# A change to a kernel

A Trainium2 kernel in Tile for eight cores. Each change is traced through the code before it is run; then its result is given, and at the end why.

## The inputs

From the reference program:

~~~python
D_MODEL = 1024
BATCH = 1
SEQ = 512
DEPTH = 2
GRID_W = 64
CTX_LEN = 256
HEAD_DIM = 64
N_Q_HEADS = 8
N_KV_HEADS = 2
GQA_GROUP = N_Q_HEADS // N_KV_HEADS
Q_W = N_Q_HEADS * HEAD_DIM
KV_W = N_KV_HEADS * HEAD_DIM
F_GROUPS = 8
F_GROUP_DIM = 64
F_W = F_GROUPS * F_GROUP_DIM
HYB_IN = Q_W + 2 * KV_W + F_W
HYB_OUT = Q_W + F_W
ROPE_HALF = HEAD_DIM // 2
ROPE_THETA = 10000.0
Q_BLOCK = 128
CONV_DIM = D_MODEL
CONV_WIDTH = 31
FFN_DIM = 2816
FFN_CONV_WIDTH = 3
N_EVEN = (DEPTH + 1) // 2
N_ODD = DEPTH // 2
NORM_EPS = 1e-6
LN_EPS = 1e-5
kernel_name = "hybrid_fourier_gqa_conformer_dit"
_drawn_inputs = setup_float32
def setup_float32(seed: int = 0) -> dict:
    key = jax.random.key(0)
    ks = jax.random.split(key, 32)
    D = D_MODEL
    nrm = lambda k, shape, s: jax.random.normal(k, shape, jnp.float32) * s
    return {
        "x": nrm(ks[0], (BATCH, SEQ, D), 1.0),
        "c": nrm(ks[1], (BATCH, D), 1.0),
        "ctx": nrm(ks[2], (BATCH, CTX_LEN, D), 1.0),
        "c_ctx": nrm(ks[3], (D,), 1.0),
        "w_ada": nrm(ks[4], (DEPTH, D, 6 * D), D ** -0.5),
        "b_ada": nrm(ks[5], (DEPTH, 6 * D), 0.02),
        "g_mix": 1.0 + nrm(ks[6], (DEPTH, D), 0.02),
        "g_ffn": 1.0 + nrm(ks[7], (DEPTH, D), 0.02),
        "w_in_hyb": nrm(ks[8], (N_EVEN, D, HYB_IN), D ** -0.5),
        "q_gain": 1.0 + nrm(ks[9], (N_EVEN, HEAD_DIM), 0.02),
        "k_gain": 1.0 + nrm(ks[10], (N_EVEN, HEAD_DIM), 0.02),
        "w_out_hyb": nrm(ks[11], (N_EVEN, HYB_OUT, D), HYB_OUT ** -0.5),
        "w_pw1": nrm(ks[12], (N_ODD, D, 2 * CONV_DIM), D ** -0.5),
        "b_pw1": nrm(ks[13], (N_ODD, 2 * CONV_DIM), 0.02),
        "w_cdw": nrm(ks[14], (N_ODD, CONV_WIDTH, CONV_DIM), CONV_WIDTH ** -0.5),
        "b_cdw": nrm(ks[15], (N_ODD, CONV_DIM), 0.02),
        "ln_g": 1.0 + nrm(ks[16], (N_ODD, CONV_DIM), 0.02),
        "ln_b": nrm(ks[17], (N_ODD, CONV_DIM), 0.02),
        "w_pw2": nrm(ks[18], (N_ODD, CONV_DIM, D), CONV_DIM ** -0.5),
        "b_pw2": nrm(ks[19], (N_ODD, D), 0.02),
        "w_up": nrm(ks[20], (DEPTH, D, 2 * FFN_DIM), D ** -0.5),
        "w_fdw": nrm(ks[21], (DEPTH, FFN_CONV_WIDTH, 2 * FFN_DIM), FFN_CONV_WIDTH ** -0.5),
        "b_fdw": nrm(ks[22], (DEPTH, 2 * FFN_DIM), 0.02),
        "w_down": nrm(ks[23], (DEPTH, FFN_DIM, D), FFN_DIM ** -0.5),
    }
def setup_float32(seed=0):
    import zlib
    import numpy as np
    out = dict(_drawn_inputs(seed))
    spreads = {}
    factors = {'ctx': 3.195,
     'g_mix': 5.769,
     'g_ffn': 2.938,
     'q_gain': 8.0,
     'k_gain': 8.0,
     'b_pw1': 25.416,
     'b_cdw': 24.659,
     'ln_g': 43.594,
     'ln_b': 45.8,
     'b_pw2': 28.682,
     'b_fdw': 3.673}
    for name, (base, spread) in spreads.items():
        noise = np.random.default_rng([zlib.crc32(name.encode()), seed]).standard_normal(out[name].shape)
        drawn = base * np.exp(spread * noise) if base else spread * noise
        out[name] = __import__('jax').numpy.asarray(drawn.astype(out[name].dtype))
    for name, factor in factors.items():
        out[name] = (out[name] * factor).astype(out[name].dtype)
    return out
def setup_inputs():
    return {k: jnp.asarray(v).astype(jnp.bfloat16) for k, v in setup_float32(0).items()}
~~~

## The kernel

This version passes the check below. Parts that the changes do not touch are left out, as marked.

~~~python
import contextlib
import math
import numpy as np
import ml_dtypes
from concourse import mybir, bass
F32 = mybir.dt.float32
F32R = mybir.dt.float32r
BF = mybir.dt.bfloat16
ACT = mybir.ActivationFunctionType
ALU = mybir.AluOpType
AX = mybir.AxisListType
ENG = mybir.EngineType
G = [list(range(8))]
CN = [(0, 1), (1, 3), (3, 5), (5, 8)]
CR = [(0, 2), (2, 4), (4, 6), (6, 7), (7, 8)]
def input_shard_spec():
    return {}
def _rope_tables():
    inv = 1.0 / (10000.0 ** (np.arange(0, 32, 2, dtype=np.float32) / 32))
    inv = np.concatenate([inv, inv])
    row = inv[:, None] * np.arange(8, dtype=np.float32)[None]
    col = inv[:, None] * np.arange(64, dtype=np.float32)[None]
    t = np.concatenate([np.tile(row, (4, 1)), np.tile(col, (4, 1))], 1)
    return np.concatenate([np.cos(t), np.sin(t)], 1).astype(np.float32)
def _rot_t():
    r = np.zeros((128, 128), np.float32)
    for h in range(4):
        b = 32 * h
        for m in range(16):
            r[b + m, b + m + 16] = -1.0
            r[b + 16 + m, b + m] = 1.0
    return np.ascontiguousarray(r.T)
def kernel(tc, ins, outs):
# ... lines 34 to 36 left out
    v, s, g, pe = nc.vector, nc.scalar, nc.gpsimd, nc.tensor
    tabd = nc.inline_tensor(_rope_tables(), name="tabd")
    n = np.arange(512)
    c512 = np.cos(2 * np.pi * np.outer(n, n) / 512) / np.sqrt(512)
    s512 = -np.sin(2 * np.pi * np.outer(n, n) / 512) / np.sqrt(512)
    fcs = nc.inline_tensor(np.concatenate([c512, s512], 1).astype(ml_dtypes.bfloat16), name="fcs")
    m = np.arange(64)
    c64 = np.concatenate([np.cos(2 * np.pi * np.outer(m, m) / 64) / 8, np.sin(2 * np.pi * np.outer(m, m) / 64) / 8], 1)
    bo = np.zeros((128, 128)); bo[:64, :64] = 1; bo[64:, 64:] = 1
    i2 = np.tile(np.eye(32), (4, 2))
    bfc = nc.inline_tensor(np.concatenate([np.eye(128), np.concatenate([c64, c64], 0), bo, i2, _rot_t()], 1).astype(ml_dtypes.bfloat16), name="bfc")
    def gate_on(inst, on):
        tc.add_manual_dep(inst.ins, on.ins.name, mybir.DependencyInfo(mybir.DependencyClass.Sync, mybir.DependencyReason.DATA), reason="gate")
        return inst
    with contextlib.ExitStack() as stack:
        stack.enter_context(tc.manual_schedule(engines={ENG.PE, ENG.Activation, ENG.DVE, ENG.SP}))
        pool = stack.enter_context(tc.sbuf_pool(name="sb", bufs=1))
        stack_a = contextlib.ExitStack()
        pool_a = stack_a.enter_context(tc.sbuf_pool(name="sba", bufs=1))
        def T(shape, dt, name, tag=None):
            return pool.tile(shape, dt, name=name, tag=tag or name)
        def TA(shape, dt, name, tag=None):
            return pool_a.tile(shape, dt, name=name, tag=tag or name)
        va1 = TA([32, 128], BF, "va1")
        vr = TA([96, 128], BF, "vr")
        vb = TA([96, 128], BF, "vb")
        vc = TA([16, 352], BF, "vc")
        xo = TA([96, 1024], BF, "xo")
        cst = T([128, 576], BF, "cst")
        ident = cst[:, 0:128]
        dft64 = cst[:, 128:256]
        i2t = cst[:, 384:416]
        rotc = cst[:, 448:576]
        tab = TA([128, 2, 72], F32, "tab")
        wa1 = TA([128, 8, 256], BF, "wa1")
        xn = TA([128, 6, 1024], BF, "xn")
        win = TA([128, 8, 256], BF, "win")
        rope = TA([128, 2, 8, 64], F32, "rope")
        fc = TA([128, 4, 1024], BF, "fc")
        wa2 = T([128, 8, 1280], BF, "wa2")
        wo = T([128, 8, 1024], BF, "wo")
        xv = ins["x"][0].rearrange("(t p) d -> p t d", p=128)
        wiv = ins["w_in_hyb"][0].rearrange("(k p) f -> p k f", p=128)
        wcd = ins["w_cdw"][0]
        v.memset(vr[:], 0.0)
        s.dma_start(out=va1[8:16, :], in_=ins["c_ctx"][:].rearrange("(k p) -> k p", p=128))
        nc.sync.dma_start(out=va1[0:8, :], in_=ins["c"][0].rearrange("(k p) -> k p", p=128))
        s.dma_start(out=xo[64:96, :], in_=ins["ctx"][0, bass.ds(pid * 32, 32), :])
        nc.sync.dma_start(out=cst[:], in_=bfc[:, :])
        nc.sync.dma_start(out=xn[:, 0:2], in_=xv[:, 0:2])
        s.preload_act_table_set("natural_log_exp_and_others")
        nc.sync.dma_start(out=xo[0:64, :], in_=ins["x"][0, bass.ds(pid * 64, 64), :])
        nc.sync.dma_start(out=wa1[:], in_=ins["w_ada"][0, :, bass.ds(pid * 256, 256)].rearrange("(k p) f -> p k f", p=128))
# ... lines 90 to 107 left out
        v.memset(wrm[:], 0.0)
        def warm(n, dst):
            for _ in range(n):
                pe.matmul(dst[:], lhsT=onesb[:], rhs=wrm[:], start=True, stop=True)
# ... lines 112 to 120 left out
        bor = TA([128, 128], F32R, "bor")
        v.tensor_copy(out=bor[:], in_=cst[:, 256:384])
        xt = TA([128, 8, 768], F32R, "xt")
        qk = TA([64, 512], F32R, "qk")
        kf = TA([64, 768], F32R, "kf")
        vt = TA([128, 6, 64], BF, "vt")
        cat = TA([128, 512], BF, "cat")
        vat = T([128, 128], F32, "vat")
        vbt = T([128, 96], F32, "vbt")
        vct = T([128, 2, 16], F32, "vct")
# ... lines 131 to 139 left out
        def load_up(i, T, halves):
            if len(wup) <= i:
                wup.append(T([128, 8, 704], BF, f"wu{i}"))
            uv = ins["w_up"][i].rearrange("(k p) f -> p k f", p=128)
            return [nc.sync.dma_start(out=wup[i][:, :, h * 352:h * 352 + 352], in_=uv[:, :, bass.ds(pid * 352 + h * 2816, 352)]) for h in halves]
        def load_down(i, T, on=None):
            wd = T([128, 3, 1024], BF, f"wd{i}")
            first = nc.sync.dma_start(out=wd[:, 0:2], in_=ins["w_down"][i, bass.ds(pid * 352, 256), :].rearrange("(k p) f -> p k f", p=128))
            if on:
                gate_on(first, on)
            nc.sync.dma_start(out=wd[0:96, 2], in_=ins["w_down"][i, bass.ds(pid * 352 + 256, 96), :])
            wdn.append(wd)
        def ada2(blocks, pa2, defer=False):
            nb = len(blocks)
            for i, b in enumerate(blocks):
                for k in range(8):
                    pe.matmul(pa2[:, i, :], lhsT=wa2[:, k, b * 128:b * 128 + 128], rhs=ch[:, k, 0:2], start=(k == 0), stop=(k == 7))
            def send():
                ms = T([128, nb], F32, f"m2s{nb}")
                v.tensor_reduce(out=ms[:], in_=pa2[:, 0:nb, :], axis=AX.X, op=ALU.add)
                m2 = T([128, 8, nb], F32, f"m2{nb}")
                with tc.collective(replica_groups=G, shared_outs=[m2[:]], sems=1, stream="c") as cc:
                    (recv,) = cc.sems
                    inc = cc.remote_dma_broadcast_einops(m2[:], ms[:], remote_sem=recv, repeat="R p f -> S p R f")
                    cc.wait_inc(recv, inc, acquire=[m2[:]])
                return m2
            return send if defer else send()
        with tc.psum_pool(name="psA", bufs=1) as pp:
            def P(tag, shape, dt=F32, bufs=1):
                return pp.tile(shape, dt, name=tag, tag=tag, bufs=bufs)
            def PG(name):
                return pp.tile([128, 512], F32, name=name, tag="g", bufs=2)
            def PW(name):
                return pp.tile([128, 1024], F32, name=name, tag="w", bufs=2)
            xps = {}
            def xevac(t, eng):
                if eng is v:
                    v.tensor_copy(out=xt[:, :, t * 128:(t + 1) * 128], in_=xps[t][:])
                elif eng is s:
                    s.activation(xt[:, :, t * 128:(t + 1) * 128], xps[t][:], ACT.Copy)
            def xpose(t, eng):
                tp = xps[t] = P("tp", [128, 8, 128], BF, 2)
                for k in range(8):
                    pe.transpose(tp[:, k, :], xn[:, t, k * 128:(k + 1) * 128], ident)
                xevac(t, eng)
            wps = PW("warm")[:, 0:512]
            pva = P("tp", [128, 1024], BF, 2)
            warm(5, wps)
            pe.transpose(pva[:, 0:32], va1[:], cst[0:32, 0:32])
            cs = TA([128, 16], F32, "cs")
            s.activation(cs[:], pva[:, 0:16], ACT.Exp, scale=-1.0)
# ... lines 191 to 195 left out
            v.tensor_copy(out=chv[:, :, :, 0], in_=csv)
            v.tensor_tensor(out=chv[:, :, :, 1], in0=csv, in1=chv[:, :, :, 0], op=ALU.subtract)
            v.tensor_copy(out=vat[:, 0:32], in_=pva[:, 0:32])
            warm(2, wps)
            sqj = TA([96, 1024], BF, "sqj")
            ssq = TA([96, 2], F32, "ssq")
# ... lines 202 to 204 left out
            s.activation(m1s[0:96, 5:6], ssq[:, 1:2], ACT.Exp, scale=0.5)
            xpose(0, v)
            xpose(1, s)
            warm(1, wps)
            pa1 = PG("pa1")
            pa1v = pa1[:, 0:8].rearrange("p (b c) -> p b c", c=4)
            for b in range(2):
                for k in range(8):
                    pe.matmul(pa1v[:, b, :], lhsT=wa1[:, k, b * 128:b * 128 + 128], rhs=ch[:, k, :], start=(k == 0), stop=(k == 7))
            ada = v.tensor_reduce(out=m1s[:, 0:4], in_=pa1[:, 0:8].rearrange("p (b h) -> p b h", h=2), axis=AX.X, op=ALU.add)
            pvb = P("tp", [128, 1024], BF, 2)
            pe.transpose(pvb[:, 0:96], vb[:], cst[0:96, 0:96])
            v.tensor_copy(out=vbt[:], in_=pvb[:, 0:96])
            m1 = TA([128, 8, 6], F32, "m1")
            with tc.collective(replica_groups=G, shared_outs=[m1[:]], sems=1) as cc:
                (recv,) = cc.sems
                inc = cc.remote_dma_broadcast_einops(m1[:], m1s[:], remote_sem=recv, repeat="R p f -> S p R f")
                cc.wait_inc(recv, inc, acquire=[m1[:]])
            m1_sent = cc.last_trigger
            gate_on(nc.sync.dma_start(out=xn[:, 4:6], in_=ins["ctx"][0].rearrange("(t p) d -> p t d", p=128)), ada)
            nc.sync.dma_start(out=win[:, :, 128:192], in_=wiv[:, :, bass.ds(kvh * 64 + 640, 64)])
            nc.sync.dma_start(out=win[:, :, 192:256], in_=wiv[:, :, bass.ds(pid * 64 + 768, 64)])
            nc.sync.dma_start(out=wa2[:, :, 0:512], in_=ins["w_ada"][0, :, bass.ds(pid * 512 + 2048, 512)].rearrange("(k p) f -> p k f", p=128))
            nc.sync.dma_start(out=fc[:], in_=fcs[:, :].rearrange("(t p) f -> p t f", p=128))
            nc.sync.dma_start(out=wo[0:64], in_=ins["w_out_hyb"][0, 0:512, :].rearrange("(r p) f -> p r f", p=64))
            nc.sync.dma_start(out=wo[64:128], in_=ins["w_out_hyb"][0, 512:1024, :].rearrange("(r p) f -> p r f", p=64))
            vs = TA([96, 128], BF, "vs")
            v.memset(vs[:], 0.0)
            nc.sync.dma_start(out=vs[0:16, :], in_=ins["g_ffn"][:, :].rearrange("i (b p) -> (i b) p", p=128))
            nc.sync.dma_start(out=vs[16:24, :], in_=ins["ln_g"][0].rearrange("(k p) -> k p", p=128))
            nc.sync.dma_start(out=vs[24:32, :], in_=ins["ln_b"][0].rearrange("(k p) -> k p", p=128))
            nc.sync.dma_start(out=vs[32:40, :], in_=ins["b_pw2"][0].rearrange("(k p) -> k p", p=128))
            nc.sync.dma_start(out=vs[40:41, :], in_=ins["b_pw1"][:, bass.ds(pid * 128, 128)])
            nc.sync.dma_start(out=vs[41:42, :], in_=ins["b_pw1"][:, bass.ds(pid * 128 + 1024, 128)])
            nc.sync.dma_start(out=vs[42:43, :], in_=ins["b_cdw"][:, bass.ds(pid * 128, 128)])
            load_up(0, T, (0, 1))
            with tc.issue_after(m1_sent.ins):
                for p0 in (0, 64):
                    g.tensor_copy(out=rope[p0:p0 + 32], in_=tab[p0:p0 + 32, :, 0:8].unsqueeze(3).to_broadcast([32, 2, 8, 64]))
                    g.tensor_copy(out=rope[p0 + 32:p0 + 64], in_=tab[p0 + 32:p0 + 64, :, 8:72].unsqueeze(2).to_broadcast([32, 2, 8, 64]))
            cosT = rope[:, 0].rearrange("p a b -> p (a b)")
            sinT = rope[:, 1].rearrange("p a b -> p (a b)")
            warm(3, wps)
            xpose(2, s)
            xpose(3, s)
            ab = TA([128, 2, 16], F32, "ab")
            v.tensor_tensor(out=ab[:], in0=m1[:, :, 0:4].rearrange("p r (b c) -> p c r b", c=2), in1=vbt[:, 0:16].rearrange("p (r b) -> p r b", b=2).unsqueeze(1).to_broadcast([128, 2, 8, 2]), op=ALU.add)
            amul = TA([128, 2, 8], F32, "amul")
            v.scalar_tensor_tensor(out=amul[:], in0=ab[:, :, 8:16], scalar=1.0, in1=vat[:, 16:24].unsqueeze(1).to_broadcast([128, 2, 8]), op0=ALU.add, op1=ALU.mult)
            v.tensor_copy(out=stc[:], in_=m1[:, :, 5:6].to_broadcast([128, 8, 2]))
            shl = TA([128, 2, 8, 2], BF, "shl")
            v.tensor_copy(out=shl[:, :, :, 0], in_=ab[:, :, 0:8])
            v.tensor_tensor(out=shl[:, :, :, 1], in0=ab[:, :, 0:8], in1=shl[:, :, :, 0], op=ALU.subtract)
            rcol = TA([128, 6], F32, "rcol")
            for p0 in (0, 64):
# ... lines 260 to 265 left out
            for k in range(8):
                if k in (3, 6):
                    s.activation(wqk[:, k, :], win[:, k, 0:128], ACT.Copy, scale=amul[:, 0, k:k + 1])
                else:
                    v.tensor_scalar(out=wqk[:, k, :], in0=win[:, k, 0:128], scalar1=amul[:, 0, k:k + 1], scalar2=None, op0=ALU.mult)
            pst = PW("pst")
            for r in range(8):
                pe.matmul(pst[0:2, r * 64:r * 64 + 64], lhsT=stc[0:96, r, :], rhs=idr[0:96, 0:64], start=True, stop=True)
            for r in range(8):
                pe.matmul(pst[0:2, 512 + r * 32:544 + r * 32], lhsT=stc[0:96, r, :], rhs=idr[0:96, 64:96], start=True, stop=True)
            srow = TA([2, 768], F32R, "srow")
            s.activation(srow[:], pst[0:2, 0:768], ACT.Copy)
            s2row = TA([2, 768], F32R, "s2row")
            s.activation(s2row[:], pst[0:2, 0:768], ACT.Square)
# ... lines 280 to 284 left out
            pvr = P("tp", [128, 1024], BF, 2)
            pe.transpose(pvr[:, 0:96], vr[:], cst[0:96, 0:96])
            gcol = TA([128, 2], F32, "gcol")
            v.tensor_copy(out=gcol[:], in_=pvr[:, 43:45])
# ... lines 289 to 291 left out
            xpose(5, v)
            pq = PW("pq")
            pqk, prot = pq[:, 0:512], pq[:, 512:1024]
            for k in range(8):
                pe.matmul(pqk, lhsT=wqk[:, k, :], rhs=xt[:, k, 0:512], start=(k == 0), stop=False)
            pe.matmul(pqk, lhsT=brow[:, 0:128], rhs=srow[:, 0:512], start=False, stop=True)
            for k in range(8):
                if k in (2, 5):
                    s.activation(wcf[:, k, :], win[:, k, 64:192], ACT.Copy, scale=amul[:, 1, k:k + 1])
                else:
                    v.tensor_scalar(out=wcf[:, k, :], in0=win[:, k, 64:192], scalar1=amul[:, 1, k:k + 1], scalar2=None, op0=ALU.mult)
            for k in range(4):
                wvl = g.tensor_scalar(out=wvf[:, k, :], in0=win[:, k, 128:256], scalar1=amul[:, 0, k:k + 1], scalar2=None, op0=ALU.mult)
            with tc.issue_after(wvl.ins):
                for q in range(4):
                    g.dma_start(out=vs[45 + 8 * q:52 + 8 * q, :].rearrange("m (h c) -> m h c", h=4), in_=wcd[0:28, bass.ds(pid * 128 + 32 * q, 32)].rearrange("(m h) c -> m h c", h=4))
                g.dma_start(out=vs[52:77:8, 0:96].rearrange("q (h c) -> q h c", h=3), in_=wcd[28:31, bass.ds(pid * 128, 128)].rearrange("h (q c) -> q h c", q=4))
                for h in range(2):
                    g.dma_start(out=vc[h * 8:h * 8 + 6, :], in_=ins["w_fdw"][:, :, bass.ds(pid * 352 + h * 2816, 352)].rearrange("i t f -> (i t) f"))
                    g.dma_start(out=vc[h * 8 + 6:h * 8 + 8, :], in_=ins["b_fdw"][:, bass.ds(pid * 352 + h * 2816, 352)])
            pbc = PG("pbc")
            for k in range(8):
                pe.matmul(pbc[0:2, 0:128], lhsT=shl[:, 1, k, :], rhs=win[:, k, 64:192], start=(k == 0), stop=(k == 7))
            for k in (6, 7):
                s.activation(wvf[:, k, :], win[:, k, 128:256], ACT.Copy, scale=amul[:, 0, k:k + 1])
            qs = TA([128, 512], F32R, "qs")
            s.activation(qs[:], pqk, ACT.Copy)
            sqq = TA([128, 512], F32R, "sqq")
            s.activation(sqq[:], qs[:], ACT.Square)
            v.tensor_copy(out=brow[:, 128:256], in_=pbc[0:2, 0:128])
            t1 = TA([128, 512], F32, "t1")
            v.scalar_tensor_tensor(out=t1[:], in0=qs[:], scalar=gcol[:, 0:1], in1=cosT, op0=ALU.mult, op1=ALU.mult)
            pk = PW("pk")
            pkc = pk[:, 0:512]
            for k in range(8):
                pe.matmul(pkc[:, 0:256], lhsT=wcf[:, k, :], rhs=xt[:, k, 512:768], start=(k == 0), stop=False)
            pe.matmul(pkc[:, 0:256], lhsT=brow[:, 128:256], rhs=srow[:, 512:768], start=False, stop=True)
            pss = pp.tile([128, 512], F32, name="pss", tag="tp", bufs=2)
# ... lines 330 to 333 left out
            kcf = TA([64, 256], F32, "kcf")
            s.activation(kcf[:], pkc[0:64, 0:256], ACT.Copy)
            sqc = TA([64, 256], F32R, "sqc")
            s.activation(sqc[:], kcf[:], ACT.Square)
# ... lines 338 to 352 left out
            def vf(ks):
                for k in ks:
                    pe.matmul(pvf[:], lhsT=wvf[:, k, :], rhs=xt[:, k, 0:512], start=(k == 0), stop=False)
# ... lines 356 to 358 left out
            s.activation(rnc[:], rnc[:], ACT.Exp, scale=-0.5)
            s.activation(kcx[:], pkc[64:128, 0:256], ACT.Copy)
            v.scalar_tensor_tensor(out=kf[:, 512:768], in0=kcf[:], scalar=gcol[0:64, 1:2], in1=rnc[:], op0=ALU.mult, op1=ALU.mult)
            v.tensor_copy(out=brow[:, 256:384], in_=pbc[0:2, 128:256])
            sps, ps, tps, ptts, sts = {}, {}, {}, {}, {}
            def scores(t):
                sp = sps[t] = PW("S")
                pe.matmul(sp[:, 0:512], lhsT=qk[:, t * 128:(t + 1) * 128], rhs=kf[:, 0:512], start=True, stop=True)
                pe.matmul(sp[:, 512:768], lhsT=qk[:, t * 128:(t + 1) * 128], rhs=kf[:, 512:768], start=True, stop=True)
            def rowmax(t):
                st = sts[t] = pool_a.tile([128, 4], F32, name="st", tag="st", bufs=4)
                v.reduce_max(out=st[:, 0:1], in_=sps[t][:, 0:768], axis=AX.X, negate=True)
            def expo(t):
                p = ps[t] = pool_a.tile([128, 768], BF, name="p", tag="p", bufs=4)
                s.activation(p[:], sps[t][:, 0:768], ACT.Exp, bias=sts[t][:, 0:1], accum_out=sts[t][:, 2:3])
            def norm(t):
                st = sts[t]
                v.reciprocal(out=st[:, 3:4], in_=st[:, 2:3])
                v.tensor_scalar(out=ps[t][:], in0=ps[t][:], scalar1=st[:, 3:4], scalar2=None, op0=ALU.mult)
            def ptrans(t):
                tp = tps[t] = P("tp", [128, 6, 128], BF, 2)
                for k in range(6):
                    pe.transpose(tp[:, k, :], ps[t][:, k * 128:(k + 1) * 128], ident)
            def pevac(t, eng):
                ptt = ptts[t] = pool_a.tile([128, 6, 128], BF, name="ptt", tag="ptt", bufs=3)
                if eng is v:
                    v.tensor_copy(out=ptt[:], in_=tps[t][:])
                else:
                    s.activation(ptt[:], tps[t][:], ACT.Copy)
            def values(t, po):
                for k in range(6):
                    pe.matmul(po[0:64, t * 128:(t + 1) * 128], lhsT=vt[:, k, :], rhs=ptts[t][:, k, :], start=(k == 0), stop=(k == 5))
            def fourier(tts):
                for tt in tts:
                    for w in range(2):
                        for h in range(2):
                            pe.matmul(py[64 * h:64 * h + 64, 0:256], lhsT=fu[:, tt, 64 * w:64 * w + 64], rhs=fc[:, tt, 512 * w + 256 * h:512 * w + 256 * h + 256], start=(tt == 0 and w == 0), stop=(tt == 3 and w == 1))
# ... lines 396 to 404 left out
            scores(2)
            s.activation(fbf[:], pvf[:], ACT.Copy)
            ptrans(0)
            rowmax(2)
# ... lines 409 to 416 left out
            pvt = pp.tile([128, 8, 128], BF, name="pvt", tag="g", bufs=2)
            for t in range(2):
                pe.transpose(pvt[:, 4 + t, 0:64], kcx[:, t * 128:(t + 1) * 128], cst[0:64, 0:64])
            for t in range(4):
                pe.transpose(pvt[:, t, 0:64], fbf[0:64, t * 128:(t + 1) * 128], cst[0:64, 0:64])
            ptrans(1)
            expo(3)
            pevac(1, s)
            v.tensor_tensor(out=vt[:], in0=pvt[:, 0:6, 0:64], in1=rcol[:].unsqueeze(2).to_broadcast([128, 6, 64]), op=ALU.mult)
            norm(2)
            wps = PW("warm")[:, 0:512]
            warm(2, wps)
            ptrans(2)
            v.tensor_tensor(out=fu[:], in0=pfu[:].rearrange("p (t f) -> p t f", t=4), in1=rcol[:, 0:4].unsqueeze(2).to_broadcast([128, 4, 128]), op=ALU.mult)
            norm(3)
            po = PG("po")
            values(0, po)
            pevac(2, s)
            py = PG("py")
            fourier((0, 1))
            ptrans(3)
            pevac(3, v)
            values(1, po)
            fourier((2, 3))
            values(2, po)
            for h in range(2):
                s.activation(cat[64:128, 256 * h:256 * h + 256], py[64 * h:64 * h + 64, 0:256], ACT.Copy)
            po3 = PW("po3")
            values(3, po3)
            s.activation(cat[0:64, 0:384], po[0:64, 0:384], ACT.Copy)
            v.tensor_copy(out=cat[0:64, 384:512], in_=po3[0:64, 384:512])
            pa2 = PG("pa2")
            m2 = ada2([0, 1, 2, 3], pa2[:, 0:20].rearrange("p (a b) -> p a b", b=2), defer=True)
            warm(1, PW("warm")[:, 0:512])
        xc = T([128, 8, 64], F32, "xc0")
        g.tensor_copy(out=xc[:], in_=xt[:, :, bass.ds(pid * 64, 64)])
        catr = T([128, 8, 64], BF, "catr")
        with tc.collective(replica_groups=G, shared_outs=[catr[:]], sems=1, stream="b") as cc:
            (recv,) = cc.sems
            inc = cc.remote_dma_broadcast_einops(catr[:], cat[:].rearrange("p (s t) -> p s t", t=64), remote_sem=recv, rearrange="R p S f -> S p R f")
            cc.wait_inc(recv, inc, acquire=[catr[:]])
        m2 = m2()
        with tc.psum_pool(name="psC", bufs=1) as pp:
            def P(tag, shape, dt=F32, bufs=1):
                return pp.tile(shape, dt, name=tag, tag=tag, bufs=bufs)
            def MM(name):
                return pp.tile([128, 512], F32, name=name, tag="mm", bufs=7)
            pvs = P("mm", [128, 1024], BF, 7)
            pe.transpose(pvs[:, 0:96], vs[:], cst[0:96, 0:96])
            v.tensor_copy(out=vat[:, 32:128], in_=pvs[:, 0:96])
            pvc = P("mm", [128, 8, 128], BF, 7)
            for j in range(2):
                pe.transpose(pvc[:, j, 0:16], vc[:, j * 128:j * 128 + 128], cst[0:16, 0:16])
            for q in range(2):
                pe.transpose(pvc[64 * q:64 * q + 64, 2, 0:16], vc[:, 256:320], cst[0:16, 0:16])
            for q in range(4):
                pe.transpose(pvc[32 * q:32 * q + 32, 3, 0:16], vc[:, 320:352], cst[0:16, 0:16])
            stack_a.close()
            pool_l = stack.enter_context(tc.sbuf_pool(name="sbl", bufs=1, reuse_waits="tile"))
            def TL(shape, dt, name, tag=None, bufs=None):
                if bufs:
                    return pool_l.tile(shape, dt, name=name, tag=tag or name, bufs=bufs)
                return pool_l.tile(shape, dt, name=name, tag=tag or name)
            wps = MM("warm")
            warm(1, wps)
            pwv = [MM("pwo") for _ in range(5)]
            pwd = lambda t, d: t[d // 2 if d < 7 else 4][:, (d % 2) * 64:(d % 2) * 64 + 64]
            for d in range(8):
                for r in range(8):
                    mm = pe.matmul(pwd(pwv, d), lhsT=wo[:, r, d * 128:(d + 1) * 128], rhs=catr[:, r, :], start=(r == 0), stop=(r == 7))
                    if d == 0 and r == 0:
                        got_cat = mm
            load_down(0, T, got_cat)
            mod0 = T([128, 8, 4], F32, "mod0")
            v.tensor_tensor(out=mod0[:], in0=m2[:], in1=vbt[:, 16:48].rearrange("p (r b) -> p r b", b=4), op=ALU.add)
            m0 = mod0[:].rearrange("p r b -> p (r b)")
            gate = {("mix", 0): m0[:, 0:8], ("ffn", 0): m0[:, 24:32]}
            amods = T([128, 3, 8], F32, "amods")
            v.scalar_tensor_tensor(out=amods[:, 0], in0=m0[:, 16:24], scalar=1.0, in1=vat[:, 32:40], op0=ALU.add, op1=ALU.mult)
            bmods = [m0[:, 8:16], None, None]
            def residual(dst, src, gt, add, pn):
                sqx = TL([128, 8, 64], BF, "sqx")
                wps = MM("warm")
                for c in range(4):
                    for d in (2 * c, 2 * c + 1):
                        if gt is not None:
                            v.scalar_tensor_tensor(out=dst[:, d, :], in0=pwd(src, d), scalar=gt[:, d:d + 1], in1=add[:, d, :], op0=ALU.mult, op1=ALU.add)
                        elif c == 3:
                            v.tensor_tensor(out=dst[:, d, :], in0=pwd(src, d), in1=add[:, d, :], op=ALU.add)
                    if gt is None and c < 3:
                        v.tensor_tensor(out=dst[:, 2 * c:2 * c + 2].rearrange("p d t -> p (d t)"), in0=src[c][:, 0:128], in1=add[:, 2 * c:2 * c + 2].rearrange("p d t -> p (d t)"), op=ALU.add)
                    s.activation(sqx[:, 2 * c:2 * c + 2], dst[:, 2 * c:2 * c + 2], ACT.Square)
                    for d in (2 * c, 2 * c + 1):
                        pe.matmul(pn[:], lhsT=onesb[:], rhs=sqx[:, d, :], start=(d == 0), stop=(d == 7))
                    if c < 2:
                        warm(1, wps)
            def norm_send(x, idx, pn, table="silu_and_others", nwarm=10):
                rs = TL([128, 64], F32, "rs")
                s.activation(rs[:], pn[:], ACT.Ln, bias=epst[:, 0:1], scale=1.0 / 1024)
                s.activation(rs[:], rs[:], ACT.Exp, scale=-0.5)
                s.preload_act_table_set(table)
                xa = TL([128, 8, 64], F32, "xa")
                v.tensor_tensor(out=xa[:], in0=x[:], in1=amods[:, idx].unsqueeze(2).to_broadcast([128, 8, 64]), op=ALU.mult)
                hss, hgs = [], []
                for c, (b, e) in enumerate(CN):
                    h1 = TL([128, e - b, 64], F32, f"h1{c}")
                    v.tensor_tensor(out=h1[:], in0=xa[:, b:e], in1=rs[:].unsqueeze(1).to_broadcast([128, e - b, 64]), op=ALU.mult)
                    hs = TL([128, e - b, 64], BF, f"hs{c}")
                    v.tensor_tensor(out=hs[:], in0=h1[:], in1=bmods[idx][:, b:e].unsqueeze(2).to_broadcast([128, e - b, 64]), op=ALU.add)
                    hss.append(hs)
                    hgs.append(TL([128, 8, (e - b) * 64], BF, f"hg{idx}_{c}", f"hg{c}"))
                wps = MM("warm")
                warm(nwarm, wps)
                with tc.collective(replica_groups=G, shared_outs=[h[:] for h in hgs], sems=4) as cc:
                    incs = [cc.remote_dma_broadcast_einops(hgs[c][:], hss[c][:].rearrange("p k t -> p (k t)"), remote_sem=cc.sems[c], repeat="R p f -> S p R f") for c in range(4)]
                    for c in range(4):
                        cc.wait_inc(cc.sems[c], incs[c], acquire=[hgs[c][:]])
                return [hgs[c][:, :, (k - b) * 64:(k - b) * 64 + 64] for c, (b, e) in enumerate(CN) for k in range(b, e)]
            def ffn(i, hv, mid=None, filler=None, extra_outs=[], tail=None):
# ... lines 536 to 540 left out
                def taps(c1, pu, n_, w0, w2):
                    v.scalar_tensor_tensor(out=c1[:, 1:n_], in0=pu[:, 0:n_ - 1], scalar=w0, in1=c1[:, 1:n_], op0=ALU.mult, op1=ALU.add)
                    v.scalar_tensor_tensor(out=c1[:, 0:n_ - 1], in0=pu[:, 1:n_], scalar=w2, in1=c1[:, 0:n_ - 1], op0=ALU.mult, op1=ALU.add)
                col = lambda j, c: vct[:, j, c:c + 1]
                qc = lambda q, c: vcq[:, q, c:c + 1]
                def up_pair(j, by_piece):
                    pus = [MM("pu"), MM("pu")]
                    order = [(h, k) for b, e in CN for h in range(2) for k in range(b, e)] if by_piece else [(h, k) for h in range(2) for k in range(8)]
                    mms = [pe.matmul(pus[h][:], lhsT=wu[:, k, h * 352 + j * 128:h * 352 + j * 128 + 128], rhs=hv[k], start=(k == 0), stop=(k == 7)) for h, k in order]
                    return pus, mms[0]
                def gate_pair(j, pus, eng):
                    cc_ = []
                    for h in range(2):
                        c1 = TL([128, 512], F32, "c1", bufs=4)
                        s.activation(c1[:], pus[h][:], ACT.Identity, scale=col(j, h * 8 + i * 3 + 1), bias=col(j, h * 8 + 6 + i))
                        taps(c1[:], pus[h][:], 512, col(j, h * 8 + i * 3), col(j, h * 8 + i * 3 + 2))
                        cc_.append(c1)
                    sa = TL([128, 512], F32, "sa", bufs=2)
                    s.activation(sa[:], cc_[0][:], ACT.Silu)
                    eng.tensor_tensor(out=act[:, j, :], in0=sa[:], in1=cc_[1][:], op=ALU.mult)
# ... lines 561 to 563 left out
                gate_pair(0, pus, g)
                pu5, pu6 = MM("pu"), MM("pu")
                for k in range(8):
                    for h in range(2):
# ... lines 568 to 591 left out
                def down(d, js):
                    if d not in pds:
                        pds[d] = MM("pd")
                    for j in js:
                        w = wid[j]
                        pe.matmul(pds[d][:], lhsT=wd[0:w, j, d * 128:(d + 1) * 128], rhs=act[0:w, j, :], start=(j == 0), stop=(j == 1))
# ... lines 598 to 605 left out
                with tc.collective(replica_groups=G, shared_outs=[r[:] for r in rcvs] + extra_outs, sems=len(CR) * (2 if tail else 1), stream="b") as cc:
                    incs = []
                    def send(c):
                        incs.append(cc.remote_dma_broadcast_einops(rcvs[c][:], snds[c][:].rearrange("p s d t -> p s (d t)"), remote_sem=cc.sems[c], rearrange="R p S f -> S p R f"))
                    def recv(c):
                        cc.wait_inc(cc.sems[c], incs[c], acquire=[rcvs[c][:]])
                    pf = {}
                    for d in range(8):
                        if d == 7 and tail:
                            for c in range(3):
                                send(c)
                            recv(0)
                            pf[0] = tail[0](0, rcvs)
                        down(d, (1,) if d < 5 else (0, 2, 1))
                        gc = gate[("ffn", i)][:, d:d + 1]
                        o, pi = snds[where[d][0]][:, :, where[d][1], :], pds[d][:].rearrange("p (s t) -> p s t", t=64)
                        if d % 2 == 0:
                            v.tensor_scalar(out=o, in0=pi, scalar1=gc, scalar2=None, op0=ALU.mult)
                        else:
                            s.activation(o, pi, ACT.Copy, scale=gc)
                    for c in range(len(incs), len(CR)):
                        if c == len(CR) - 1 and tail:
                            tail[1](cc, 0, pf[0])
                        send(c)
                    for c in range(len(pf), len(CR)):
                        recv(c)
                    if tail:
                        for c in range(1, len(CR)):
                            tail[1](cc, c, tail[0](c, rcvs))
                        tail[2](cc)
                return rcvs
            x1 = TL([128, 8, 64], F32, "x1")
            pn = P("sm", [128, 64])
            residual(x1, pwv, gate[("mix", 0)], xc, pn)
            hv = norm_send(x1, 0, pn)
            v.tensor_copy(out=vct[:], in_=pvc[:, 0:2, 0:16])
            for q in range(2):
                v.tensor_copy(out=vcq[64 * q:64 * q + 64, 0], in_=pvc[64 * q:64 * q + 64, 2, 8 * q:8 * q + 8])
            for q in range(4):
                v.tensor_copy(out=vcq[32 * q:32 * q + 32, 1], in_=pvc[32 * q:32 * q + 32, 3, 8 * (q % 2):8 * (q % 2) + 8])
            wp1 = TL([128, 8, 256], BF, "wp1")
            wp2 = TL([128, 8, 1024], BF, "wp2")
            dg = TL([128, 4, 8, 32], BF, "dg")
            upd = TL([128, 544], BF, "upd")
            g.memset(upd[:], 0.0)
            nid = TL([128, 128], F32R, "nid")
            g.tensor_scalar(out=nid[:], in0=cst[:, 0:128], scalar1=-1.0, scalar2=None, op0=ALU.mult)
            u4 = TL([128, 4, 544], BF, "u4")
            g.memset(u4[:], 0.0)
            v.tensor_tensor(out=dg[:].rearrange("p h j c -> p (h j) c"), in0=vat[:, 77:109].unsqueeze(2).to_broadcast([128, 32, 32]), in1=i2t.unsqueeze(1).to_broadcast([128, 32, 32]), op=ALU.mult)
            def mid0(first):
                gate_on(nc.sync.dma_start(out=wa2[:, :, 512:1280], in_=ins["w_ada"][1, :, bass.ds(pid * 768, 768)].rearrange("(k p) f -> p k f", p=128)), first)
                pv1 = ins["w_pw1"][0].rearrange("(k p) f -> p k f", p=128)
                nc.sync.dma_start(out=wp1[:, :, 0:128], in_=pv1[:, :, bass.ds(pid * 128, 128)])
                nc.sync.dma_start(out=wp1[:, :, 128:256], in_=pv1[:, :, bass.ds(pid * 128 + 1024, 128)])
                nc.sync.dma_start(out=wp2[:], in_=ins["w_pw2"][0].rearrange("(k p) f -> p k f", p=128))
            m2b = []
            def mid02():
                m2b.append(ada2([4, 5, 6, 7, 8, 9], P("sm", [128, 10, 2])))
            rcvs = ffn(0, hv, mid=mid0, filler=mid02)
            mod1 = T([128, 8, 6], F32, "mod1")
# ... lines 667 to 669 left out
            gate[("ffn", 1)] = m1f[:, 40:48]
            v.scalar_tensor_tensor(out=amods[:, 1], in0=m1f[:, 8:16], scalar=1.0, in1=vat[:, 24:32], op0=ALU.add, op1=ALU.mult)
            v.scalar_tensor_tensor(out=amods[:, 2], in0=m1f[:, 32:40], scalar=1.0, in1=vat[:, 40:48], op0=ALU.add, op1=ALU.mult)
            bmods[1], bmods[2] = m1f[:, 0:8], m1f[:, 24:32]
            gb = TL([128, 8], F32, "gb")
            v.tensor_tensor(out=gb[:], in0=gate[("mix", 1)], in1=vat[:, 64:72], op=ALU.mult)
            pgrs = []
            gbc = TL([128, 8, 128], BF, "gbc")
# ... lines 678 to 681 left out
            def sumsq(c):
                for d in range(*CR[c]):
                    pe.matmul(pn[:], lhsT=onesb[:], rhs=sqx[:, d, :], start=(d == 0), stop=(d == 7))
            for c, (b, e) in enumerate(CR):
                pr = MM("pr")
                n_ = (e - b) * 64
                for r in range(8):
# ... lines 689 to 696 left out
            for h in range(2):
                pgr = MM("pgr")
                for d in range(4):
                    pe.matmul(pgr[:, d * 128:(d + 1) * 128], lhsT=gbc[:, 4 * h + d, :], rhs=ident, start=True, stop=True)
# ... lines 701 to 704 left out
            for h in range(2):
                s.activation(grow[:, 512 * h:512 * h + 512], pgrs[h][:], ACT.Copy)
            def fold(eng, rs_):
                for r in rs_:
                    eng.tensor_tensor(out=wp2[:, r, :], in0=wp2[:, r, :], in1=grow[:], op=ALU.mult)
            fold(g, (6, 7))
            fold(v, (0, 1, 2, 3))
            HV = [(0, 5), (5, 8)]
            pas, pgs = [MM("pa") for _ in HV], [MM("pg") for _ in HV]
            first = None
            for b, e in CN:
                for q, (r0, r1) in enumerate(HV):
                    for o, pt in ((128, pgs[q]), (0, pas[q])):
                        for k in range(b, e):
                            mm = pe.matmul(pt[:, 0:(r1 - r0) * 64], lhsT=wp1[:, k, o:o + 128], rhs=hv[k][:, r0:r1, :], start=(k == 0), stop=(k == 7))
                            first = first or mm
            gate_on(load_up(1, TL, (0, 1))[0], first)
            load_down(1, TL)
            wps = MM("warm")
            warm(1, wps)
            tg = TL([128, 512], F32, "tg")
            SP4 = [(12, 332), (332, 527)]
            sel = []
            for q, (r0, r1) in enumerate(HV):
                b, e = r0 * 64, r1 * 64
                s.activation(tg[:, b:e], pgs[q][:, 0:e - b], ACT.Sigmoid, bias=vat[:, 73:74])
                v.scalar_tensor_tensor(out=upd[:, 15 + b:15 + e], in0=pas[q][:, 0:e - b], scalar=vat[:, 72:73], in1=tg[:, b:e], op0=ALU.add, op1=ALU.mult)
            cv = TL([128, 512], BF, "cv")
            for q in range(2):
                b, e = SP4[q]
                for cg in range(4):
                    ps = MM("sel")
                    for h in range(4):
                        pe.matmul(ps[32 * h:32 * h + 32, 0:e - b], lhsT=ident[:, 32 * cg:32 * cg + 32], rhs=upd[:, b + h:e + h], start=True, stop=True)
                    if cg % 2 == 0:
                        s.activation(u4[:, cg, b:e], ps[:, 0:e - b], ACT.Copy)
                    else:
                        v.tensor_copy(out=u4[:, cg, b:e], in_=ps[:, 0:e - b])
            s.preload_act_table_set("natural_log_exp_and_others")
            fold(v, (4, 5))
            for q in range(2):
                pcv = MM("pcv")
                for m_ in range(8):
                    for cg in range(4):
                        pe.matmul(pcv[32 * cg:32 * cg + 32, 0:256], lhsT=dg[:, cg, m_, :], rhs=u4[:, cg, 256 * q + 4 * m_:256 * q + 4 * m_ + 256], start=(m_ == 0), stop=(m_ == 7))
                s.activation(cv[:, 256 * q:256 * q + 256], pcv[:, 0:256], ACT.Identity, bias=vat[:, 74:75])
            wps = MM("warm")
            warm(6, wps)
            cvr = TL([128, 8, 64], BF, "cvr")
            with tc.collective(replica_groups=G, shared_outs=[cvr[:]], sems=1, stream="b") as cc:
                (recv,) = cc.sems
                inc = cc.remote_dma_broadcast_einops(cvr[:], cv[:].rearrange("p (s t) -> p s t", t=64), remote_sem=recv, rearrange="R p S f -> S p R f")
                cc.wait_inc(recv, inc, acquire=[cvr[:]])
            sql = TL([128, 8, 64], BF, "sql")
            pl = MM("pl")
            pl2 = MM("pl2")
            for r in range(8):
                pe.matmul(pl[:, 0:64], lhsT=meanb[:], rhs=cvr[:, r, :], start=(r == 0), stop=(r == 7))
            for h in range(2):
                if h == 0:
                    s.activation(sql[:, 0:4], cvr[:, 0:4], ACT.Square)
                else:
                    v.tensor_tensor(out=sql[:, 4:8], in0=cvr[:, 4:8], in1=cvr[:, 4:8], op=ALU.mult)
                for r in range(4 * h, 4 * h + 4):
                    pe.matmul(pl2[:, 0:64], lhsT=meanb[:], rhs=sql[:, r, :], start=(r == 0), stop=False)
            mu = TL([128, 64], F32, "mu")
            v.tensor_copy(out=mu[:], in_=pl[:, 0:64])
            mu2 = TL([128, 64], F32R, "mu2")
            s.activation(mu2[:], pl[:, 0:64], ACT.Square)
            pe.matmul(pl2[:, 0:64], lhsT=nid[:], rhs=mu2[:], start=False, stop=True)
            xl = TL([128, 8, 64], F32, "xl")
            wide = lambda t: t.unsqueeze(1).to_broadcast([128, 4, 64])
            tall = lambda a, h: vat[:, a + 4 * h:a + 4 * h + 4].unsqueeze(2).to_broadcast([128, 4, 64])
            half = lambda t, h: t[:, 4 * h:4 * h + 4]
            v.tensor_tensor(out=half(xl, 0), in0=half(cvr, 0), in1=wide(mu[:]), op=ALU.subtract)
            var = TL([128, 64], F32, "var")
            v.tensor_scalar(out=var[:], in0=pl2[:, 0:64], scalar1=0.0, scalar2=None, op0=ALU.max)
            v.tensor_tensor(out=half(xl, 1), in0=half(cvr, 1), in1=wide(mu[:]), op=ALU.subtract)
            g.tensor_tensor(out=half(xl, 1), in0=half(xl, 1), in1=tall(48, 1), op=ALU.mult)
            v.tensor_tensor(out=half(xl, 0), in0=half(xl, 0), in1=tall(48, 0), op=ALU.mult)
            s.activation(var[:], var[:], ACT.Ln, bias=epst[:, 1:2])
            s.activation(var[:], var[:], ACT.Exp, scale=-0.5)
            s.preload_act_table_set("silu_and_others")
            for h in range(2):
                v.tensor_tensor(out=half(xl, h), in0=half(xl, h), in1=wide(var[:]), op=ALU.mult)
                v.tensor_tensor(out=half(xl, h), in0=half(xl, h), in1=tall(56, h), op=ALU.add)
            ls = TL([128, 8, 64], BF, "ls")
            wps = MM("warm")
            warm(8, wps)
            pww = [MM("pw") for _ in range(5)]
            for b, e in ((0, 2), (2, 4), (4, 8)):
                s.activation(ls[:, b:e], xl[:, b:e], ACT.Silu)
                for d in range(8):
                    for r in range(b, e):
                        pe.matmul(pwd(pww, d), lhsT=wp2[:, r, d * 128:(d + 1) * 128], rhs=ls[:, r, :], start=(r == 0 and (d % 2 == 0 or d == 7)), stop=(r == 7 and (d % 2 == 1 or d == 6)))
            s.preload_act_table_set("natural_log_exp_and_others")
            x3 = TL([128, 8, 64], F32, "x3")
            pn = P("sm", [128, 64])
            residual(x3, pww, None, xb, pn)
            hv = norm_send(x3, 2, pn)
            x3h = TL([128, 2, 8, 64], BF, "x3h")
            v.tensor_copy(out=x3h[:, 0], in_=x3[:])
            v.tensor_tensor(out=x3h[:, 1], in0=x3[:], in1=x3h[:, 0], op=ALU.subtract)
            x3t = TL([64, 1024], F32, "x3t")
            def x3_tokens():
                for hf in range(2):
                    px = MM("px")
                    for dd in range(4):
                        for e in range(2):
                            pe.matmul(px[0:64, dd * 128:(dd + 1) * 128], lhsT=x3h[:, e, hf * 4 + dd, :], rhs=ident, start=(e == 0), stop=(e == 1))
                    s.activation(x3t[:, hf * 512:(hf + 1) * 512], px[0:64, :], ACT.Copy)
            ogs = [TL([64, 8, 256], BF, f"og{c}") for c in range(4)]
            dsts = [ogs[b // 2][:, :, (b % 2) * 128:(b % 2) * 128 + (e - b) * 128] for b, e in CR]
            def final_sum(c, rcvs):
                b, e = CR[c]
                pf = MM("pf")
                for r in range(8):
                    for dd in range(e - b):
                        pe.matmul(pf[dd * 64:dd * 64 + 64, 0:128], lhsT=rcvs[c][:, r, dd * 64:(dd + 1) * 64], rhs=ident, start=(r == 0), stop=(r == 7))
                return pf
            og_incs = []
            def final_send(cc, c, pf):
                b, e = CR[c]
                ot = TL([64, (e - b) * 128], BF, f"ot{c}")
                for dd in range(e - b):
                    v.tensor_tensor(out=ot[:, dd * 128:dd * 128 + 128], in0=pf[dd * 64:dd * 64 + 64, 0:128], in1=x3t[:, (b + dd) * 128:(b + dd + 1) * 128], op=ALU.add)
                og_incs.append(cc.remote_dma_broadcast_einops(dsts[c], ot[:], remote_sem=cc.sems[len(CR) + c], repeat="R p f -> S p R f"))
            def final_recv(cc):
                for c in range(len(CR)):
                    cc.wait_inc(cc.sems[len(CR) + c], og_incs[c], acquire=[dsts[c]])
# ... lines 835 to 839 left out
~~~

## The check

Each version is built for the chip and then run in the instruction-level simulator with its race detector on. The run must end, and the outputs must be finite and agree with the reference within bounds. A version can fail by a data race, a semaphore race, a deadlock, NaN or inf, wrong values, a read of memory that it has not written, or a refusal by the build. The simulator fills memory that was never written with NaN and refuses most reads of bytes that still belong to an earlier tile. Tile gives a tile its slot at its first write; tiles of one tag take their slots in the order in which the code first writes them, while other ready work may be reordered; a deadlock over slots is found when the kernel is built.

## Change 1, to the kernel above

~~~diff
--- before.py
+++ after.py
@@ -60,7 +60,7 @@
         va1 = TA([32, 128], BF, "va1")
         vr = TA([96, 128], BF, "vr")
         vb = TA([96, 128], BF, "vb")
-        vc = TA([16, 352], BF, "vc")
+        vc = T([16, 352], BF, "vc")
         xo = TA([96, 1024], BF, "xo")
         cst = T([128, 576], BF, "cst")
         ident = cst[:, 0:128]
@@ -228,7 +228,7 @@
             nc.sync.dma_start(out=fc[:], in_=fcs[:, :].rearrange("(t p) f -> p t f", p=128))
             nc.sync.dma_start(out=wo[0:64], in_=ins["w_out_hyb"][0, 0:512, :].rearrange("(r p) f -> p r f", p=64))
             nc.sync.dma_start(out=wo[64:128], in_=ins["w_out_hyb"][0, 512:1024, :].rearrange("(r p) f -> p r f", p=64))
-            vs = TA([96, 128], BF, "vs")
+            vs = T([96, 128], BF, "vs")
             v.memset(vs[:], 0.0)
             nc.sync.dma_start(out=vs[0:16, :], in_=ins["g_ffn"][:, :].rearrange("i (b p) -> (i b) p", p=128))
             nc.sync.dma_start(out=vs[16:24, :], in_=ins["ln_g"][0].rearrange("(k p) -> k p", p=128))
@@ -447,7 +447,7 @@
             v.tensor_copy(out=cat[0:64, 384:512], in_=po3[0:64, 384:512])
             pa2 = PG("pa2")
             m2 = ada2([0, 1, 2, 3], pa2[:, 0:20].rearrange("p (a b) -> p a b", b=2), defer=True)
-            warm(1, PW("warm")[:, 0:512])
+            warm(3, PW("warm")[:, 0:512])
         xc = T([128, 8, 64], F32, "xc0")
         g.tensor_copy(out=xc[:], in_=xt[:, :, bass.ds(pid * 64, 64)])
         catr = T([128, 8, 64], BF, "catr")
@@ -461,24 +461,12 @@
                 return pp.tile(shape, dt, name=tag, tag=tag, bufs=bufs)
             def MM(name):
                 return pp.tile([128, 512], F32, name=name, tag="mm", bufs=7)
-            pvs = P("mm", [128, 1024], BF, 7)
-            pe.transpose(pvs[:, 0:96], vs[:], cst[0:96, 0:96])
-            v.tensor_copy(out=vat[:, 32:128], in_=pvs[:, 0:96])
-            pvc = P("mm", [128, 8, 128], BF, 7)
-            for j in range(2):
-                pe.transpose(pvc[:, j, 0:16], vc[:, j * 128:j * 128 + 128], cst[0:16, 0:16])
-            for q in range(2):
-                pe.transpose(pvc[64 * q:64 * q + 64, 2, 0:16], vc[:, 256:320], cst[0:16, 0:16])
-            for q in range(4):
-                pe.transpose(pvc[32 * q:32 * q + 32, 3, 0:16], vc[:, 320:352], cst[0:16, 0:16])
             stack_a.close()
             pool_l = stack.enter_context(tc.sbuf_pool(name="sbl", bufs=1, reuse_waits="tile"))
             def TL(shape, dt, name, tag=None, bufs=None):
                 if bufs:
                     return pool_l.tile(shape, dt, name=name, tag=tag or name, bufs=bufs)
                 return pool_l.tile(shape, dt, name=name, tag=tag or name)
-            wps = MM("warm")
-            warm(1, wps)
             pwv = [MM("pwo") for _ in range(5)]
             pwd = lambda t, d: t[d // 2 if d < 7 else 4][:, (d % 2) * 64:(d % 2) * 64 + 64]
             for d in range(8):
@@ -486,6 +474,10 @@
                     mm = pe.matmul(pwd(pwv, d), lhsT=wo[:, r, d * 128:(d + 1) * 128], rhs=catr[:, r, :], start=(r == 0), stop=(r == 7))
                     if d == 0 and r == 0:
                         got_cat = mm
+                if d == 3:
+                    pvs = P("mm", [128, 1024], BF, 7)
+                    pe.transpose(pvs[:, 0:96], vs[:], cst[0:96, 0:96])
+                    s.activation(vat[:, 32:128], pvs[:, 0:96], ACT.Copy)
             load_down(0, T, got_cat)
             mod0 = T([128, 8, 4], F32, "mod0")
             v.tensor_tensor(out=mod0[:], in0=m2[:], in1=vbt[:, 16:48].rearrange("p (r b) -> p r b", b=4), op=ALU.add)
@@ -637,6 +629,13 @@
             x1 = TL([128, 8, 64], F32, "x1")
             pn = P("sm", [128, 64])
             residual(x1, pwv, gate[("mix", 0)], xc, pn)
+            pvc = P("mm", [128, 8, 128], BF, 7)
+            for j in range(2):
+                pe.transpose(pvc[:, j, 0:16], vc[:, j * 128:j * 128 + 128], cst[0:16, 0:16])
+            for q in range(2):
+                pe.transpose(pvc[64 * q:64 * q + 64, 2, 0:16], vc[:, 256:320], cst[0:16, 0:16])
+            for q in range(4):
+                pe.transpose(pvc[32 * q:32 * q + 32, 3, 0:16], vc[:, 320:352], cst[0:16, 0:16])
             hv = norm_send(x1, 0, pn)
             v.tensor_copy(out=vct[:], in_=pvc[:, 0:2, 0:16])
             for q in range(2):
@@ -768,17 +767,17 @@
                 for r in range(4 * h, 4 * h + 4):
                     pe.matmul(pl2[:, 0:64], lhsT=meanb[:], rhs=sql[:, r, :], start=(r == 0), stop=False)
             mu = TL([128, 64], F32, "mu")
-            v.tensor_copy(out=mu[:], in_=pl[:, 0:64])
             mu2 = TL([128, 64], F32R, "mu2")
             s.activation(mu2[:], pl[:, 0:64], ACT.Square)
+            s.activation(mu[:], pl[:, 0:64], ACT.Copy)
             pe.matmul(pl2[:, 0:64], lhsT=nid[:], rhs=mu2[:], start=False, stop=True)
             xl = TL([128, 8, 64], F32, "xl")
             wide = lambda t: t.unsqueeze(1).to_broadcast([128, 4, 64])
             tall = lambda a, h: vat[:, a + 4 * h:a + 4 * h + 4].unsqueeze(2).to_broadcast([128, 4, 64])
             half = lambda t, h: t[:, 4 * h:4 * h + 4]
-            v.tensor_tensor(out=half(xl, 0), in0=half(cvr, 0), in1=wide(mu[:]), op=ALU.subtract)
             var = TL([128, 64], F32, "var")
             v.tensor_scalar(out=var[:], in0=pl2[:, 0:64], scalar1=0.0, scalar2=None, op0=ALU.max)
+            v.tensor_tensor(out=half(xl, 0), in0=half(cvr, 0), in1=wide(mu[:]), op=ALU.subtract)
             v.tensor_tensor(out=half(xl, 1), in0=half(cvr, 1), in1=wide(mu[:]), op=ALU.subtract)
             g.tensor_tensor(out=half(xl, 1), in0=half(xl, 1), in1=tall(48, 1), op=ALU.mult)
             v.tensor_tensor(out=half(xl, 0), in0=half(xl, 0), in1=tall(48, 0), op=ALU.mult)
~~~

### Trace

1. The diff, in order.
- `vc` moves from `TA` to `T` (704 B per partition).
- `vs` moves from `TA` to `T` (256 B).
- The last `PW("warm")` in psA gets 3 matmuls instead of 1.
- The `pvs` and `pvc` blocks and one `MM("warm")` leave the head of psC (tag "mm", 7 banks).
- `pvs` returns inside the `wo` loop after d=3; its evacuation moves from DVE to ACT and writes `vat[:, 32:128]`.
- `pvc` returns after `residual(x1, ...)`, before `norm_send`.
- In the layer norm, `mu` is written by ACT after `mu2`, and `half(xl, 0)` now follows `var`.

2. `vs` and `vc` and the closing pool. `stack_a.close()` now runs before `pe.transpose(pvs[:, 0:96], vs[:], ...)` and before the reads of `vc`. Could those reads meet bytes already given to a `TL` tile? `T` takes from `pool`, entered on `stack`, which stays open. The other operands are `cst`, also from `T`, and PSUM. Nothing else moved past the close: `xt` is read by the `xc` copy and `cat` by the collective, both still before it. With the move of pools, the late reads are of tiles whose pool stays open.

3. Bytes written before they are read.
- `vs` gets a memset over all 96 rows, then SP DMAs for rows 0 to 42 and Pool DMAs. q=0 writes rows 45..51 and q=3 rows 69..75; the stepped DMA fills columns 0:96 of rows 52, 60, 68 and 76. Every other byte is zero, so no NaN enters.
- `vc` has no memset. h=0 writes rows 0:6 and 6:8, and h=1 writes rows 8:14 and 14:16, all 352 columns. All 16 rows are covered.
- Python names are unchanged, so the printed writers reach the new tiles. The growth is 960 B per partition, and some tiles are left out, so the total cannot be formed.

4. The extra warms. `warm(3, ...)` writes one psA tile three times with start and stop both True; nothing reads it. All three are TensorE writes to one bank, and the Trainium skill's page on TensorE says matmuls start and complete in program order. They precede the pool's close.

5. Slots of "mm", by first write. d=0,1 fill pwo0; d=2,3 fill pwo1; then comes pvs; d=4,5 fill pwo2; d=6 goes to pwo3 and d=7 to pwo4 (`t[d // 2 if d < 7 else 4]`, column offsets 0 and 64). That is six tiles. Residual's `warm` is the seventh, and `pn` has tag "sm" in the eighth bank. No wait falls inside the `wo` loop except on psA's banks, whose last printed consumer is the deferred `tensor_reduce` of `pa2`. That is written on DVE by `m2 = m2()` before psC opens and needs only earlier PE work.

6. Correction to step 5: d=6 indexes `t[3]` at column 0, and d=7 indexes `t[4]` at column 64. The tile count remains five, so the slot count stands.

7. Does pvs disturb an open accumulation group? A 2-byte transpose clears the bits of its bank. It runs after the r=7 matmul of d=3 has stopped, and it has a bank of its own. The group of d=4 then starts with start=True in pwo2. Nothing is open in pvs's bank. Its 96 columns are even and contiguous, so each pair fills an aligned word.

8. `s.activation(vat[:, 32:128], pvs[:, 0:96], ACT.Copy)`. ACT may read bf16 from PSUM at element alignment, and the output is fp32 in SBUF. Who reads `vat` next? `amods[:, 0]` on DVE uses `vat[:, 32:40]`, later in the code; Tile derives that cross-engine wait from the recorded accesses. Later readers include `vat[:, 77:109]` for `dg` and `tall(48, 1)` on GpSimd, covered alike. The earlier DVE write covers only 0:32. Is there a cycle? ACT waits on PE at d=3, PE at d=3 waits on `catr` and `vs`, and neither waits on `amods`. Closed.

9. pvc as the eighth tile. A slot must be free: pvs was released after the ACT copy, and pwo0 after the DVE reads of d=0 and d=1 in residual. Either one is consumed by work that needs no later PE instruction. For c=3, PE's last matmul into `pn` waits on `sqx` d=7, which needs pwo4 and DVE; then the pvc transposes run. `norm_send` next opens its `warm`, the ninth tile, and more pwo slots have been read by then. DVE executes `norm_send`'s operations, which need `rs` from `pn`, and then the vct and vcq copies, which need pvc. `pn` and pvc are both earlier on PE than anything waiting for `hg`. No circle of waits forms.

10. pvc's contents. j=0,1 fill 128 partitions at indices 0 and 1; q=0,1 fill 64 partitions each at index 2; q=0..3 fill 32 each at index 3. The copies read `pvc[:, 0:2, 0:16]`, `pvc[64q.., 2, ...]` and `pvc[32q.., 3, ...]`, all written. Each output start is 0, 32, 64 or 96, a valid column tile, and 16 columns is an even count. The vct copies still come before `ffn` in DVE order. The inner lines of ffn are partly left out, and nothing here rests on them.

11. The removed `wps = MM("warm")`. Is the kernel-level name used before its next binding? `residual` and `norm_send` bind their own, and the later printed uses rebind it first. The omitted ffn lines do not show a use either way.

12. Layer norm. ACT runs Square into `mu2`, then Copy into `mu`, both reading `pl`, with no DVE access of that bank left. PE's `nid` matmul needs `mu2` only and closes `pl2` with stop=True. DVE then runs `var` from `pl2`, then `half(xl, 0)` and `half(xl, 1)` reading `mu`. Does any DVE read of `mu` precede its writer? Both follow the ACT Copy in the code and get a semaphore. GpSimd's multiply on `half(xl, 1)` still follows that half's subtract. ACT's Ln needs `var`, whose chain ends at `mu2`, so no cycle exists. `mu`, `mu2`, `var` and `xl` have separate tags, so the changed first-write order does not exchange their slots. The values are the same copies in fp32.

13. Weighing. The riskiest new access is the late read of `vs` and `vc` after `stack_a.close()`, closed by `vc = T(...)` and `vs = T(...)`. Next is the eighth "mm" tile, closed by residual's DVE reads and the ACT copy. No printed line leads to a fault; the remaining risk lies in omitted lines and in space. The version is expected to pass.

Verdict before the run: it passes the check (chance of passing: 90 in 100).

### Result

The version passed the check.

## Why change 1 passed

A near version deadlocked:

~~~text
concourse.bass_interp.DeadlockException: Deadlock detected!
Core 0, ins I-681, BassTilePoolBoundary (release boundary of pool sba) from kernel.py::464 deadlocked waiting for instruction I-797, InstMatmult from kernel.py::638 to complete in instruction I-681
Core 0, ins I-681, BassTilePoolBoundary (release boundary of pool sba) from kernel.py::464 deadlocked waiting for instruction I-798, InstMatmult from kernel.py::638 to complete in instruction I-681
Core 0, ins I-681, BassTilePoolBoundary (release boundary of pool sba) from kernel.py::464 deadlocked waiting for instruction I-791, InstMatmult from kernel.py::634 to complete in instruction I-681
[cut]
~~~

From that version to this one:

~~~diff
--- before.py
+++ after.py
@@ -61,5 +61,5 @@
         vr = TA([96, 128], BF, "vr")
         vb = TA([96, 128], BF, "vb")
-        vc = TA([16, 352], BF, "vc")
+        vc = T([16, 352], BF, "vc")
         xo = TA([96, 1024], BF, "xo")
         cst = T([128, 576], BF, "cst")
@@ -229,5 +229,5 @@
             nc.sync.dma_start(out=wo[0:64], in_=ins["w_out_hyb"][0, 0:512, :].rearrange("(r p) f -> p r f", p=64))
             nc.sync.dma_start(out=wo[64:128], in_=ins["w_out_hyb"][0, 512:1024, :].rearrange("(r p) f -> p r f", p=64))
-            vs = TA([96, 128], BF, "vs")
+            vs = T([96, 128], BF, "vs")
             v.memset(vs[:], 0.0)
             nc.sync.dma_start(out=vs[0:16, :], in_=ins["g_ffn"][:, :].rearrange("i (b p) -> (i b) p", p=128))
~~~

The easiest break was the wait at `stack_a.close()`, now that the `pvc` transposes come after `residual(x1, pwv, ...)`. The line that keeps it right is `vc = T([16, 352], BF, "vc")`: `pool` stays open, so the release of `sba` has no reader of `vc` to wait for.

The near version left `vc` and `vs` in `TA`. Its message says I-681, "release boundary of pool sba", waits for matmuls I-797, I-798 and I-791. The two source places it prints for them fit the `pvc[32 * q:...]` and `pvc[:, j, 0:16]` transposes, both readers of `vc`. That part of the rule comes from the message: the boundary waits for accesses to the pool's tiles, later ones included.

The return edge is not named, so it is likely this: PE must first run the `pn` matmuls on `sqx`. `sqx` and `x1` are `TL` tiles in `pool_l`, opened after the close, and likely wait on the boundary for reused bytes.

The message as printed, cut short, shows no reader of `vs`. Its transpose after d == 3 follows only `wo`/`catr` matmuls, neither from `TL`, so whether `vs` alone would deadlock is not run.

In the kernel before the change these transposes stood ahead of the close.

On a chip. No chip run of this version is shown, and a pass in the simulator leaves that open.

The trace in hindsight. The forecast was right. Step 2 decided it by finding the two lines, but for another reason: it asked about overwritten bytes, whereas the near run shows a boundary that waits for late readers until nothing moves. Step 9 looked for a circle of waits over PSUM slots and `pn`; its answer holds, but it did not ask whether `sqx` or `x1` waits for the release of `sba`.

Step 5 is false in "No wait falls inside the `wo` loop except on psA's banks": the matmuls read `catr`, which has `acquire=[catr[:]]`, and step 8 says so itself. Step 6, headed a correction, changes nothing.

The pass settles the seven-slot "mm" order and the space. Steps 10 and 11 meet left-out ffn lines and say so.

To carry over. When reads of a tile move past the close of its pool, check what the release waits for as well as whose bytes are read: a late reader queued behind work on the reused space can deadlock, and a tile from a pool that stays open removes that wait.
